# Encoder step with stick-breaking and latent attention, convolution, gating and MLPs

A Trainium2 kernel in Tile, and a series of changes to it. Each change is traced through the code, then its result is given.

The kernel keeps 384 tokens of activations in SBUF and streams weight chunks through a ring with 4 slots per tag, splitting each operand of most weight products into a high and a low F32R part so that three matmuls form one product. The even layer runs stick-breaking attention and a short convolution, the odd layer runs latent attention and a spatial gate, and MLPs use the same product helpers. PSUM is shared out by tag: 3 `mm` banks, 3 `at` banks and 2 `aux` banks. In the odd layer the PE queue follows program order from `manual_schedule` on, and the generators behind `spatial` and `fill` issue independent products in counted steps between the attention stages. Semaphores derived from the recorded reads and writes order the engines, and a tile gets its slot at its first write.

## The inputs

The reference program's inputs, by name, type and shape:

~~~text
x_prompt: float32 [1, 256, 1024]
x_sample: float32 [8, 16, 1024]
cache_sb_k: float32 [1, 8, 512, 8, 64]
cache_sb_v: float32 [1, 8, 512, 8, 64]
state_conv: float32 [1, 8, 2, 512]
cache_mla_ckv: float32 [1, 8, 512, 256]
cache_mla_kpe: float32 [1, 8, 512, 32]
mix_pre_g: float32 [2, 1024]
mix_post_g: float32 [2, 1024]
ffn_pre_g: float32 [2, 1024]
ffn_post_g: float32 [2, 1024]
even_w_in: float32 [1, 1024, 3072]
even_w_conv: float32 [1, 3, 512]
even_w_out: float32 [1, 1024, 1024]
odd_w_in: float32 [1, 1024, 1696]
sgu_ln_g: float32 [1, 512]
sgu_ln_b: float32 [1, 512]
sgu_w_s: float32 [1, 4, 128, 128]
sgu_b_s: float32 [1, 4, 128]
mla_q_norm_g: float32 [1, 384]
mla_kv_norm_g: float32 [1, 256]
mla_w_uq: float32 [1, 384, 768]
mla_w_uk: float32 [1, 8, 64, 256]
mla_w_uv: float32 [1, 8, 256, 64]
odd_w_out: float32 [1, 1024, 1024]
ffn_w_up: float32 [2, 1024, 4096]
ffn_w_down: float32 [2, 4096, 1024]
~~~

## The kernel

This version passes the check below. Parts that the changes do not touch are left out, as marked.

~~~python
from contextlib import ExitStack, nullcontext
import numpy as np
import concourse.bass as bass
import concourse.tile as tile
from concourse import mybir
from concourse._compat import with_exitstack
F32 = mybir.dt.float32
F32R = mybir.dt.float32r
AF = mybir.ActivationFunctionType
ALU = mybir.AluOpType
AX = mybir.AxisListType
P = 128
D = 1024
KT = D // P
TP, NB, TS = 256, 8, 16
TOK = TP + NB * TS
NT = TOK // P
PAST = 512
EPS = 1e-6
H = 8
NPAIR = H // 2
MLA_SCALE = 1.0 / float(np.sqrt(96.0))
BIG = -float(2.0 ** 100)
KL = PAST + TS
HK = KL // 2
RING = 2 * KL
G_MIX_PRE, G_MIX_POST, G_FFN_PRE, G_FFN_POST = 0, 2, 4, 6
SM_CONV, SM_QG, SM_KVG, SM_N = 64, 76, 79, 81
@with_exitstack
def encoder_step_kernel(ctx: ExitStack, tc: tile.TileContext, a):
# ... lines 31 to 33 left out
    const = ctx.enter_context(tc.tile_pool(name="const", bufs=1))
    res = ctx.enter_context(tc.tile_pool(name="res", bufs=1))
    ring = ctx.enter_context(tc.tile_pool(name="ring", bufs=4))
    wk = ctx.enter_context(tc.tile_pool(name="wk", bufs=1))
    ps = ctx.enter_context(tc.tile_pool(name="ps", bufs=1, space=bass.MemoryType.PSUM))
    def psum(tag):
        return ps.tile([P, 512], F32, name="ps_" + tag, tag=tag, bufs={"mm": 3, "at": 3, "aux": 2}[tag])
# ... lines 41 to 47 left out
    def load(name, dst):
        nc.sync.dma_start(out=dst, in_=a[name])
        return dst
    xall = res.tile([P, KT, TOK], F32, name="x")
    x = [xall[:, k, :] for k in range(KT)]
    XS = {}
    def new_xs():
        XS["h"] = [res.tile([P, TOK], F32R, name=f"xh{k}") for k in range(KT)]
        XS["l"] = [res.tile([P, TOK], F32R, name=f"xl{k}") for k in range(KT)]
    def xs(k):
        return XS["h"][k], XS["l"][k]
    small = const.tile([P, SM_N], F32, name="small")
    ones = const.tile([P, 512], F32, name="ones")
    vec.memset(ones, 1.0)
    nones = const.tile([P, 1], F32, name="nones")
    vec.memset(nones, -1.0)
    pones = ones[:, :P]
    ponesr = const.tile([P, P], F32R, name="ponesr")
    vec.tensor_copy(ponesr, pones)
    epst = const.tile([P, 1], F32, name="epst")
    vec.memset(epst, EPS)
    ident = const.tile([P, P], F32, name="ident")
    identr = const.tile([P, P], F32R, name="identr")
    def gain(i, k):
        return small[:, i * KT + k:i * KT + k + 1]
    def load_x(k0, k1, eng=None):
        (eng or nc.sync).dma_start(out=xall[:, k0:k1, :], in_=a["x"][:, k0:k1, :])
    load_x(0, 1, nc.scalar)
    load_x(1, 2, nc.scalar)
    nc.scalar.preload_act_table_set("natural_log_exp_and_others")
    def split_into(hi, lo, src, eng=vec):
        nc.scalar.copy(hi, src)
        eng.tensor_tensor(out=lo, in0=src, in1=hi.bitcast(F32), op=ALU.subtract)
    def raw_tile():
        return ring.tile([P, RING], F32, name="raw")
    def hi_tile():
        return ring.tile([P, RING], F32R, name="whi")
    def chunk(src, between=None, eng=vec):
        n = src.shape[-1]
        raw, hi, lo = raw_tile(), hi_tile(), ring.tile([P, RING], F32R, name="wlo")
# ... lines 88 to 101 left out
    def warm_up(*cols):
        scratch = psum("aux")
        for n in cols:
            mm(scratch[:, :n], pones, ones[:, :n], start=True, stop=True)
    keep = tc.keep_in_program_order
    def mm3(out, w, x_, start, stop):
        mm(out, w[0], x_[0], start=start, stop=False)
        mm(out, w[0], x_[1], start=False, stop=False)
        return mm(out, w[1], x_[0], start=False, stop=stop)
    def cut(pair, sl):
        return pair[0][:, sl], pair[1][:, sl]
    def rsqrt(out, src, n):
        act(out=out, in_=src, func=AF.Ln, scale=1.0 / n, bias=epst)
        act(out=out, in_=out, func=AF.Exp, scale=-0.5)
    def rstd_tokens(t, n):
# ... lines 117 to 119 left out
        r = wk.tile([P, NT], F32, name="r_tok")
        rsqrt(r, pt[:, :NT], n)
        return r
    def rstd_bcast(tiles, n, name, w=pones, after=None):
        pt = psum("aux")
        for j, t in enumerate(tiles):
            with tc.issue_after(after) if after and j == 0 else nullcontext():
                last = mm(pt[:, :TOK], w, t, start=(j == 0), stop=(j == len(tiles) - 1))
        if after:
            keep_warm(last.ins, 12)
        r = wk.tile([P, TOK], F32, name=name, tag="rpost" if name == "rkb" else name)
        rsqrt(r, pt[:, :TOK], n)
        return r
    def square_acc(acc, src, first, order=lambda ins: ins, eng=pool):
# ... lines 134 to 136 left out
        sq = wk.tile([P, TOK], F32, name="sq", tag="t15", bufs=4)
# ... lines 138 to 141 left out
    class OutNorm:
        def __init__(self, g_post):
            self.acc = wk.tile([P, TOK], F32, name="acc")
            self.g_post = g_post
            self.last = None
        def put(self, o, m, p_, after):
            if m < KT - 1:
                square_acc(self.acc, p_, m == 0)
            else:
                self.after = after
                self.last = wk.tile([P, TOK], F32, name="sql", tag="t15", bufs=4)
                self.last_square = act(out=self.last, in_=p_, func=AF.Square).ins
            vec.tensor_scalar(out=o[m], in0=p_, scalar1=gain(self.g_post, m), scalar2=None, op0=ALU.mult)
        def rstd(self):
            return rstd_bcast([self.acc, self.last], D, "rpost", after=self.after)
    class Norms:
        ORDER = ("t1 x1 h1 t2 x2 h2 l1 t3 x3 h3 l2 s1 t4 x4 h4 l3 s2 t5 x5 h5 l4 s3 t6 x6 h6 l5 s4 t7 x7 h7 l6 l7 a2 s5 a3 s6 "
                 "a4 s7 t0 x0 a5 s0 a6 a7 a0")
        def __init__(self, nrm, o, g_pre):
            self.o, self.g_pre = o, g_pre
            self.last_square = nrm and nrm.last_square
            if nrm:
                self.a0 = wk.tile([P, TOK], F32, name="a0", tag="t15", bufs=4)
                self.b0 = wk.tile([P, TOK], F32, name="b0", tag="t15", bufs=4)
# ... lines 166 to 170 left out
        def scale_o(self, k, eng):
            return eng.tensor_tensor(out=self.o[k], in0=self.o[k], in1=self.r, op=ALU.mult)
        def add_o(self, k, eng):
            return eng.tensor_tensor(out=x[k], in0=x[k], in1=self.o[k], op=ALU.add)
        def hi(self, k):
            return act(out=xs(k)[0], in_=x[k], func=AF.Copy, scale=gain(self.g_pre, k))
        def lo(self, k):
            h, l = xs(k)
            return stt(out=l, in0=x[k], scalar=gain(self.g_pre, k), in1=h.bitcast(F32), op0=ALU.mult, op1=ALU.subtract)
        def square_alone(self, k):
            if k == 1:
                self.acc = self.sq[k] = wk.tile([P, TOK], F32, name="acc")
            else:
                self.sq[k] = wk.tile([P, TOK], F32, name="sq", tag="t15", bufs=4)
            keep(act(out=self.sq[k], in_=x[k], func=AF.Square))
        def add_square(self, k):
            self.last_add = keep(tt(out=self.acc, in0=self.acc, in1=self.sq[k], op=ALU.add)).ins
# ... lines 188 to 225 left out
    def pre_rstd(acc):
        h = wk.tile([P, TOK], F32R, name="acch", tag="t15", bufs=4)
        l = wk.tile([P, TOK], F32R, name="accl", tag="t15", bufs=4)
        split_into(h, l, acc)
        return rstd_bcast([h, l], D, "rb", ponesr)
    later, begun = [], []
    def group(src, order, evac, norm=None, between=None, tags=("mm", "mm", "mm", "at"), fifth=None):
        pss = [psum(t) for t in tags]
        for i, c in enumerate(order):
# ... lines 235 to 255 left out
        def leave():
            for m, p_ in enumerate(pss):
                evac(m, p_[:, :TOK], ins.ins)
        wide["n"] = 4
        later.append(leave)
    def dense(src, mts, rhs, nk, evac, eng=vec, tag=None):
        for i, m in enumerate(mts):
            k0 = len(begun)
            if k0:
                p_, w = begun.pop()
                wide["n"] += 1
            else:
                p_ = psum(tag) if tag else psum_dense()
            for c in range(0, nk, KT):
                if not k0:
                    w = chunk(src[i] if nk <= KT else src[i, c // KT], eng=eng)
                for kk in range(k0, min(KT, nk)):
                    k = c + kk
                    ins = mm3(p_[:, :TOK], cut(w, slice(kk * P, (kk + 1) * P)), rhs(k), k == 0, k == nk - 1)
                    if i == 1 and k == nk // 2:
                        with tc.issue_after(ins.ins):
                            while later:
                                later.pop(0)()
            if i == 0 and later:
                later.append(lambda m=m, p_=p_, ins=ins: evac(m, p_[:, :TOK], ins.ins))
            else:
                evac(m, p_[:, :TOK], ins.ins)
    def token_major(src, evac):
        pss = [psum("mm") for _ in range(NT)]
        for c in range(KT // 2):
            w = chunk(src[c])
            for kk in range(2):
                k = 2 * c + kk
                h, l = xs(k)
                w_ = cut(w, slice(kk * 512, (kk + 1) * 512))
                for t in range(NT):
                    sl = slice(t * P, (t + 1) * P)
                    for j, (x_, y_) in enumerate(((h, w_[0]), (h, w_[1]), (l, w_[0]))):
                        mm(pss[t], x_[:, sl], y_, start=(k == 0 and j == 0), stop=(k == KT - 1 and j == 2))
                        if k == KT - 1 and j == 2:
                            evac(t, pss[t])
                        yield
    def out_proj(src, o, order, g_post, **kw):
        nrm = OutNorm(g_post)
        def evac(m, p_, after):
            nrm.put(o, m, p_, after)
        group(src[0], order, evac, **kw)
        wide["on"] = True
        dense(src[1], range(4, 8), xs, KT, evac)
        return nrm
    NF = 4 * KT
    LAST = 3
    def turn(k):
        pt = psum("aux")
        for t in range(NT):
            nc.tensor.transpose(out=pt[:, t * P:(t + 1) * P], in_=x[k][:, t * P:(t + 1) * P], identity=ident)
        nc.scalar.copy(x[k], pt[:, :TOK])
    def down_last(hp, hh, hl):
        gb = hp.tile([P, D], F32, name="gb")
        nc.sync.dma_start(out=gb, in_=a["g_last"])
        xt = xall.rearrange("p k (t c) -> p t k c", t=NT)
        pss = [[psum(tag) for tag in ("mm", "at")] for _ in range(NT)]
        def product(t, k, w, halves=range(2)):
            sl = slice(t * P, (t + 1) * P)
            for j in halves:
                out, hi, lo = pss[t][j], w[0][:, j * 512:(j + 1) * 512], w[1][:, j * 512:(j + 1) * 512]
                mm(out, hh[k][:, sl], hi, start=(k == 0), stop=False)
                mm(out, hh[k][:, sl], lo, start=False, stop=False)
                mm(out, hl[k][:, sl], hi, start=False, stop=(k == NF - 1))
        def finish(t):
            ss = wk.tile([P, 2], F32, name="ss", bufs=2)
            parts = []
            for j in range(2):
# ... lines 329 to 332 left out
                for i in range(2):
                    parts.append(wk.tile([P, 256], F32, name="part", tag="t15", bufs=4))
                    tt(out=parts[-1], in0=pss[t][j][:, i * 256:(i + 1) * 256],
                       in1=gb[:, j * 512 + i * 256:j * 512 + (i + 1) * 256], op=ALU.mult)
            r = wk.tile([P, 1], F32, name="r_last", bufs=2)
# ... lines 338 to 355 left out
    def mlp(layer, norm):
# ... lines 357 to 359 left out
        with tc.tile_pool(name=f"mlp{layer}", bufs=1) as hp:
            def up(m, p_, _):
                if not rbs:
                    rbs.append(pre_rstd(norm.acc))
                h_r = hp.tile([P, TOK], F32, name="h_r", bufs=2)
                stt(out=h_r, in0=p_, scalar=0.0, in1=rbs[0], op0=ALU.max, op1=ALU.mult)
                hh[m] = hp.tile([P, TOK], F32R, name=f"hh{m}")
                hl[m] = hp.tile([P, TOK], F32R, name=f"hl{m}")
                act(out=hh[m], in_=h_r, func=AF.Square)
                h2 = hp.tile([P, TOK], F32, name="h_2", bufs=2)
# ... lines 370 to 379 left out
            o = [wk.tile([P, TOK], F32, name="o0", tag="rqb")]
            o += [res.tile([P, TOK], F32, name=f"o{k}", tag=f"xl{k}") for k in range(1, KT)]
            def down(m, p_, after):
                nrm.put(o, m, p_, after)
# ... lines 384 to 387 left out
    def split_mix(k, src):
        split_into(XS["h"][k], XS["l"][k], src)
    def softplus(hp, z, n, out, order=None, **dims):
        e = hp.tile([P, 512], F32, name="sp_e", bufs=3)[:, :n]
# ... lines 392 to 397 left out
    def even_layer(norm):
        rbs = []
        with tc.tile_pool(name="even", bufs=1) as hp:
            o = [hp.tile([P, TOK], F32, name=f"o{k}") for k in range(KT)]
            q, k_ = o[:NPAIR], o[NPAIR:]
            v = [hp.tile([P, 512], F32, name=f"v{t}") for t in range(NT)]
# ... lines 404 to 413 left out
            def nothing():
                pass
# ... lines 416 to 425 left out
            with tc.issue_after(evacs[NPAIR - 1].ins):
                vec.tensor_copy(identr, ident)
                for n, w_ in (("sb_mask_new", 512), ("sb_mask", TOK), ("trin", P)):
                    m_ = load(n, hp.tile([P, 512], F32, name="sp_e", bufs=3)[:, :w_])
                    masks.append(hp.tile([P, w_], F32R, name=n, tag="wT" if w_ == 512 else n, bufs=2 if w_ == 512 else 1))
                    vec.tensor_copy(masks[-1], m_)
            trin = masks[2]
            bsel = load("bsel", hp.tile([P, NB], F32, name="bsel"))
            sel = load("sel", hp.tile([P, 64], F32, name="sel"))
            parm = load("parm", hp.tile([P, P], F32, name="parm"))
            def vev(t, p_):
                act(out=v[t], in_=p_, func=AF.Copy, scale=r[:, t:t + 1])
                pool.dma_start(out=a["o_sbv"][:, t, :], in_=v[t])
            for _ in token_major(a["w_v"], vev):
                pass
            def add_sums(z, sp, n, stop):
                h, l = (hp.tile([P, 512], F32R, name=i, bufs=2)[:, :n] for i in ("sph", "spl"))
                if n == 512:
                    h4, l4 = (i.rearrange("p (g b i) -> p g b i", g=NPAIR, b=NB) for i in (h, l))
                    split_into(h4, l4, sp, vec)
                else:
                    split_into(h, l, sp, vec)
                mm(z, trin, h, start=False, stop=False, skip_group_check=True)
                mm(z, trin, l, start=False, stop=stop, skip_group_check=True)
            spn = hp.tile([P, NB, H, TS], F32, name="spn")
            att = hp.tile([P, NPAIR, TOK], F32, name="att")
            cmix = hp.tile([P, 4, TOK], F32, name="cmix")
            qbd = hp.tile([P, NPAIR, NB, 32], F32, name="qbd")
# ... lines 454 to 459 left out
            NE = TP + 2 + NB * (TS + 2)
            cst = hp.tile([P, 4, NB + 1, 2], F32, name="cst")
            nc.sync.dma_start(out=cst, in_=a["conv_state"])
            csto = hp.tile([P, 4, NB + 1, 2], F32, name="csto")
            def views(t):
                return t[:, 0:TP + 2], t[:, TP + 2:NE].rearrange("p (b i) -> p b i", b=NB)
            ring_c = {}
            def conv(m, p_, _):
                j, part = m // 3, m % 3
                if part == 0:
                    g = hp.tile([P, TOK], F32, name="cv_g", tag="cv", bufs=5)
                    tt(out=g, in0=p_, in1=rb, op=ALU.mult)
                    ring_c["g"] = g
                elif part == 1:
                    u = hp.tile([P, TOK], F32, name="cv_u", tag="cv", bufs=5)
                    tt(out=u, in0=p_, in1=rb, op=ALU.mult)
                    ext = hp.tile([P, NE], F32, name="cv_e", tag="cv", bufs=5)
# ... lines 477 to 485 left out
                    y = hp.tile([P, NE], F32, name="cv_y", tag="cv", bufs=5)
                    n = NE - 2
                    def wc(i):
                        return small[:, SM_CONV + 3 * j + i:SM_CONV + 3 * j + i + 1]
# ... lines 490 to 500 left out
            def conv_products():
                for m in range(12):
                    p_, w = psum("mm"), chunk(a["w_conv_in"][m])
                    for k in range(KT):
                        w_, (h, l) = cut(w, slice(k * P, (k + 1) * P)), xs(k)
                        for j, (x_, y_) in enumerate(((w_[0], h), (w_[0], l), (w_[1], h))):
                            mm(p_[:, :TOK], x_, y_, start=(k == 0 and j == 0), stop=(k == KT - 1 and j == 2))
                            if k == KT - 1 and j == 2:
                                conv(m, p_[:, :TOK], None)
                            yield
            products = conv_products()
            def fill(n):
                for _ in zip(range(n), products):
                    pass
            init = hp.tile([P, NB], F32, name="init")
            nones128 = nones.broadcast_to([P, P])
            def new_scores():
                zs = []
                for e in range(2):
                    zs.append(psum("at"))
                    mm(zs[e], identr, masks[0], start=True, stop=False)
                for e in range(2):
                    rows = slice(e * 64, e * 64 + 64)
                    for p in range(NPAIR):
                        mm(zs[e][:, p * P:(p + 1) * P], k_[p][rows, TP:], q[p][rows, TP:], start=False,
                           stop=(p == NPAIR - 1))
                    softplus(hp, zs[e], 512, spn[:, :, e::2, :], "p (g b i) -> p b g i", g=NPAIR, b=NB)
                return zs
            def new_sums(zs):
                ws = []
                for e in range(2):
                    fill(5 * e)
                    add_sums(zs[e], spn[:, :, e::2, :].rearrange("p b g i -> p g b i"), 512, True)
                    ws.append(hp.tile([P, 512], F32, name="w", tag="cum", bufs=2))
                    act(out=ws[e], in_=zs[e], func=AF.Exp)
                return ws
            def new_bias():
                sps = hp.tile([P, P], F32, name="sps", tag="pm", bufs=2)
                vec.reduce_sum(sps, spn.rearrange("p b h i -> p (h i) b"), axis=AX.X)
                pi = psum("aux")
                mm(pi[:, :NB], sps, bsel, start=True, stop=True)
                vec.tensor_copy(init, pi[:, :NB])
            def new_values(ws):
                po = psum("aux")
                for e in range(2):
                    rows = slice(e * 64, e * 64 + 64)
                    for p in range(NPAIR):
                        h = 2 * p + e
                        mm(po[rows, p * P:(p + 1) * P], v[2][:, h * 64:h * 64 + 64], ws[e][:, p * P:(p + 1) * P],
                           start=True, stop=True, tile_position=(0, e * 64))
                nc.scalar.copy(att[:, :, TP:], po.rearrange("p (g t) -> p g t", g=NPAIR))
            kcs, vcs = {}, {}
            def load_past(to, name, b):
                to[b] = []
                for c in range(2):
                    to[b].append(hp.tile([P, 2, PAST], F32, name=name, tag="c", bufs=6))
                    nc.sync.dma_start(out=to[b][c], in_=a[name][b, :, 2 * c:2 * c + 2, :])
            def load_keys(b):
                if b < NB:
                    load_past(kcs, "sb_kT", b)
            def past_scores(b):
                kc = kcs.pop(b)
                z = psum("at")
                for p in range(NPAIR):
                    mm(z[32 * p:32 * p + 32, :], qbd[:, p, b, :], kc[p // 2][:, p % 2, :], start=True, stop=True,
                       tile_position=(0, 32 * p))
                load_past(vcs, "sb_v", b)
                return z
            def past_weights(b, z):
                sp = hp.tile([P, 512], F32, name="sp", bufs=2)
                softplus(hp, z, 512, sp)
                w = hp.tile([P, 512], F32, name="cum", bufs=2)
# ... lines 573 to 576 left out
            def past_turn(w):
# ... lines 578 to 580 left out
                wT = hp.tile([P, 512], F32, name="wT", bufs=2)
                nc.scalar.copy(wT, pt)
                return wT
            def past_values(b, wT):
                vc = vcs.pop(b)
                po = psum("aux")
                for k in range(4):
                    for p in range(NPAIR):
                        mm(po[32 * p:32 * p + 32, 0:P], wT[:, k * P + 32 * p:k * P + 32 * p + 32],
                           vc[k // 2][:, k % 2, p * P:(p + 1) * P], start=(k == 0), stop=(k == 3), tile_position=(0, 32 * p))
                pm = hp.tile([P, P], F32, name="pm", bufs=2)
                tt(out=pm, in0=po[:, :P], in1=parm, op=ALU.mult)
                return pm
            def past_add(b, pm):
                pa = psum("aux")
                mm(pa[:, :64], pm, sel, start=True, stop=True)
                dst = att[:, :, TP + b * 16:TP + (b + 1) * 16]
                tt(out=dst, in0=pa[:, :64].rearrange("p (g i) -> p g i", g=NPAIR), in1=dst, op=ALU.add)
            def prompt_mask():
                z = psum("at")
                mm(z[:, :TOK], identr, masks[1], start=True, stop=False)
                return z
            def prompt_scores(h, z):
                p, e = h // 2, h % 2
                rows = slice(e * 64, e * 64 + 64)
                mm(z[:, 0:256], k_[p][rows, 0:128], q[p][rows, 0:256], start=False, stop=False)
                mm(z[:, 256:384], k_[p][rows, 128:256], q[p][rows, 128:256], start=False, stop=True)
                sp = hp.tile([P, 512], F32, name="sp", bufs=2)[:, :TOK]
                softplus(hp, z[:, :TOK], TOK, sp)
                return z, sp
            def prompt_sums(z, sp):
                add_sums(z[:, :TOK], sp, TOK, False)
                mm(z[:, 128:256], nones128, sp[:, 256:384], start=False, stop=True, skip_group_check=True)
                w = hp.tile([P, TOK], F32, name="wp", bufs=3)
                act(out=w, in_=z[:, :TOK], func=AF.Exp)
                return w
            def prompt_values(p, ws):
                po = psum("aux")
                for t, (cols, src) in enumerate(((slice(0, 256), slice(0, 256)), (slice(128, 256), slice(256, 384)))):
                    for e in range(2):
                        h = 2 * p + e
                        mm(po[e * 64:e * 64 + 64, cols], v[t][:, h * 64:h * 64 + 64], ws[e][:, src], start=(t == 0),
                           stop=(t == 1), tile_position=(0, e * 64))
                nc.scalar.copy(att[:, p, :TP], po[:, :TP])
# ... lines 625 to 663 left out
            for k in (4, 5):
                spare = hp.tile([P, 2, 512], F32R, name="xs_e", tag="c", bufs=6)
# ... lines 666 to 672 left out
    def rope(hp, src, dst, rows):
        sw = wk.tile([P, TOK], F32, name="rp_s", tag="t15", bufs=4)
# ... lines 675 to 679 left out
    def odd_layer(norm):
        rbs = []
        with tc.tile_pool(name="odd", bufs=1) as hp, ExitStack() as ctx_odd:
            o = [hp.tile([P, TOK], F32, name=f"o{k}") for k in range(KT)]
            cs = hp.tile([P, 1024], F32, name="cs")
            for i, n in enumerate(("cos", "sin")):
                ring_t[n] = load(n, cs[:, i * TOK:(i + 1) * TOK])
            maskr = hp.tile([P, TOK], F32R, name="maskr")
            mask = hp.tile([P, PAST], F32, name="pr", bufs=2)[:, :TOK]
            nc.sync.dma_start(out=mask, in_=a["mla_mask"])
            qc = [hp.tile([P, TOK], F32, name=f"sg{i}") for i in range(3)]
            kv = [hp.tile([P, TOK], F32, name=f"kv{i}") for i in range(2)]
            kpe = hp.tile([P, TOK], F32, name="kpe")
            accq = wk.tile([P, TOK], F32, name="acc")
            acck = wk.tile([P, TOK], F32, name="acck", tag="t15", bufs=4)
            kz = []
            def lat(m, p_, _):
# ... lines 697 to 705 left out
                else:
                    kz.append(wk.tile([P, TOK], F32, name="kz", tag="t15", bufs=4))
                    tt(out=kz[0], in0=p_, in1=rb, op=ALU.mult)
            group(a["w_lat_r"], range(4), lat, norm, fifth=a["w_lat"][0])
            wide["on"] = True
            dense(a["w_lat"], range(4, 6), xs, KT, lat)
            rb, r = rbs
            wide["on"] = False
            ln = hp.tile([P, 1024], F32, name="ln")
            lng, lnb = load("ln_g", ln[:, :512]), load("ln_b", ln[:, 512:])
            vn01 = hp.tile([P, 1024], F32, name="vn01")
            vn = [vn01[:, :512], vn01[:, 512:], hp.tile([P, 512], F32, name="vn2")]
            def vev(t, p_):
                act(out=vn[t], in_=p_, func=AF.Copy, scale=r[:, t:t + 1])
            def layer_norm(t):
                st = hp.tile([P, 6], F32, name="bst", bufs=2)
                vec.bn_stats(st, vn[t])
                mv = hp.tile([P, 2], F32, name="bag", bufs=2)
                vec.bn_aggr(mv, st)
                rv = hp.tile([P, 1], F32, name="brv", bufs=2)
                rsqrt(rv, mv[:, 1:2], 1)
                stt(out=vn[t], in0=vn[t], scalar=mv[:, 0:1], in1=lng, op0=ALU.subtract, op1=ALU.mult)
                stt(out=vn[t], in0=vn[t], scalar=rv, in1=lnb, op0=ALU.mult, op1=ALU.add)
                if t == NT - 1:
                    pool.dma_start(out=a["o_sgu"], in_=vn[t])
            def steps(products):
                def go(n):
                    for _ in zip(range(n), products):
                        pass
                return go
            ctx_odd.enter_context(tc.manual_schedule(engines={mybir.EngineType.PE}))
            spatial = steps(token_major(a["w_sv"], vev))
            spatial(14)
            rqb = rstd_bcast([accq], 384, "rqb")
            spatial(4)
            rkb = rstd_bcast([acck], 256, "rkb")
            spatial(9)
            qch, qcl = [], []
            for c in range(3):
                g = small[:, SM_QG + c:SM_QG + c + 1]
                qch.append(hp.tile([P, TOK], F32R, name=f"qch{c}", tag=f"att{c}"))
                qcl.append(hp.tile([P, TOK], F32R, name=f"qcl{c}", tag=("att3", "sg3", "qx")[c]))
                stt(out=qc[c], in0=qc[c], scalar=g, in1=rqb, op0=ALU.mult, op1=ALU.mult)
                split_into(qch[c], qcl[c], qc[c])
            kvs = hp.tile([P, 1024], F32R, name="kvs", tag="qlh")
            kvh = [kvs[:, c * TP:(c + 1) * TP] for c in range(2)]
            kvl = [kvs[:, 512 + c * TP:512 + (c + 1) * TP] for c in range(2)]
            for c in range(2):
                stt(out=kv[c], in0=kv[c], scalar=small[:, SM_KVG + c:SM_KVG + c + 1], in1=rkb, op0=ALU.mult,
                    op1=ALU.mult)
                split_into(kvh[c], kvl[c], kv[c][:, :TP], vec)
            rope(hp, kz[0], kpe, P)
            vec.tensor_copy(maskr, mask)
            q8 = [o[h][:, :TP] for h in range(H)]
            k8 = hp.tile([P, NPAIR, 2, TP], F32, name="k8")
            pool.memset(k8[96:128, :, 0, :], 0.0)
            pool.memset(k8[0:32, :, 1, :], 0.0)
            for e, rows in enumerate((slice(64, 96), slice(32, 64))):
                nc.sync.dma_start(out=k8[rows, :, e, :],
                                  in_=kpe[rows, :TP].rearrange("p (g t) -> p g t", g=1).broadcast_to([32, NPAIR, TP]))
            for p in range(NPAIR):
                pool.memset(q8[2 * p][96:128, :], 0.0)
                pool.memset(q8[2 * p + 1][0:32, :], 0.0)
            qn = [o[2 * p][:, TP:] for p in range(NPAIR)]
            qst = hp.tile([96, NB, H, TS], F32R, name="qst")
            def ev(on_vec, out, src):
# ... lines 772 to 775 left out
            def qev(m, p_, _):
# ... lines 777 to 781 left out
                else:
                    qr = wk.tile([P, TOK], F32, name="qr", tag="t15", bufs=4)
                    act(out=qr, in_=p_, func=AF.Copy, scale=MLA_SCALE)
                    qp = hp.tile([P, PAST], F32, name="pr", bufs=2)[:, :TOK]
                    rope(hp, qr, qp, P)
                    qs = hp.tile([P, 2, P], F32R, name="qs", bufs=2)
# ... lines 788 to 797 left out
            def prompt_keys():
                w = chunk(a["w_ukc"], eng=vec)
                for p in range(NPAIR):
                    p_ = psum("at")
                    for c in range(2):
                        mm3(p_[:, :TP], cut(w, slice(c * 512 + p * P, c * 512 + (p + 1) * P)), (kvh[c], kvl[c]), c == 0,
                            c == 1)
                    vec.tensor_copy(k8[0:64, p, 0, :], p_[0:64, :TP])
                    nc.scalar.copy(k8[64:128, p, 1, :], p_[64:128, :TP])
            def queries(m0, m1):
                dense(a["w_uq"][m0:m1], range(m0, m1), lambda k: (qch[k], qcl[k]), 3, qev, vec, "at")
            kvn = hp.tile([P, 256], F32, name="kvn")
            def new_rows():
                p_ = psum("aux")
                for c in range(2):
                    nc.tensor.transpose(out=p_[:, c * P:(c + 1) * P], in_=kv[c][:, TP:], identity=ident)
                nc.scalar.copy(kvn, p_[:, :256])
            vt = [hp.tile([P, 512], F32, name=f"vt{t}") for t in range(2)]
            def prompt_latent_values():
                w = chunk(a["w_uv"], eng=vec)
                for t in range(2):
                    p_ = psum("at")
                    sl = slice(t * P, (t + 1) * P)
                    for c in range(2):
                        wv = cut(w, slice(c * 512, (c + 1) * 512))
                        mm(p_, kvh[c][:, sl], wv[0], start=(c == 0), stop=False)
                        mm(p_, kvh[c][:, sl], wv[1], start=False, stop=False)
                        mm(p_, kvl[c][:, sl], wv[0], start=False, stop=(c == 1))
                    nc.scalar.copy(vt[t], p_)
            ql = []
            def latent_queries():
                qlh = hp.tile([P, 2, NB, H, TS], F32R, name="qlh")
                qll = hp.tile([P, 2, NB, H, TS], F32R, name="qll")
                ql.extend((qlh, qll))
                w_uk = load("w_ukn", raw_tile()[:, :1024])
                for half in range(2):
                    banks = [psum("at"), psum("aux")]
                    for j in range(2):
                        p = 2 * half + j
                        for c in range(2):
                            for e, p_ in enumerate(banks):
                                rows = slice(e * 64, e * 64 + 64)
                                mm(p_[:, (2 * j + c) * P:(2 * j + c + 1) * P],
                                   w_uk[rows, p * 256 + c * P:p * 256 + (c + 1) * P], qn[p][rows, :], start=True, stop=True)
                    for e, p_ in enumerate(banks):
                        src = p_.rearrange("p (j q i) -> p j q i", j=2, i=TS)
                        hi, lo = (t.rearrange("p c b (g e) i -> p g e (c b) i", e=2)[:, 2 * half:2 * half + 2, e, :, :] for t in ql)
                        split_into(hi, lo, src)
            queries(4, 5)
            new_rows()
            spatial(9)
            queries(5, 6)
            spatial(6)
            queries(0, 2)
            spatial(9)
            queries(2, 4)
            spatial(9)
            prompt_keys()
            spatial(3)
            prompt_latent_values()
            spatial(72)
            latent_queries()
            qlh, qll = ql
            ol = [hp.tile([P, NB, H, TS], F32, name=f"ol{c}", tag=("ol", "cs")[c]) for c in range(2)]
            att = [hp.tile([P, TOK], F32, name=f"att{p}") for p in range(NPAIR)]
            heads = []
            def prompt_scores(h):
                p, e = h // 2, h % 2
                s = psum("at")
                mm(s[:, :TOK], identr, maskr, start=True, stop=False)
                mm(s[:, 0:128], q8[h][:, 0:128], k8[:, p, e, 0:128], start=False, stop=False)
                mm(s[:, 128:384], q8[h][:, 128:256], k8[:, p, e, :], start=False, stop=True)
                nm = hp.tile([P, 2], F32, name="nm", bufs=2)
                sm = hp.tile([P, 2], F32, name="sm", bufs=2)
                pr = hp.tile([P, TOK], F32, name="prp", bufs=2)
                qs = (slice(0, 128), slice(128, 384))
                for i in range(2):
                    vec.reduce_max(nm[:, i:i + 1], s[:, qs[i]], axis=AX.X, negate=True)
                for i in range(2):
                    act(out=pr[:, qs[i]], in_=s[:, qs[i]], func=AF.Exp, bias=nm[:, i:i + 1], accum_out=sm[:, i:i + 1])
                vec.reciprocal(sm, sm)
                for i in range(2):
                    vec.tensor_scalar(out=pr[:, qs[i]], in0=pr[:, qs[i]], scalar1=sm[:, i:i + 1], scalar2=None,
                                      op0=ALU.mult)
                return pr
            def prompt_weights(pr):
                pt = psum("aux")
                for i in range(3):
                    nc.tensor.transpose(out=pt[:, i * P:(i + 1) * P], in_=pr[:, i * P:(i + 1) * P], identity=ident)
                pT = hp.tile([P, TOK], F32, name="pTp", bufs=2)
                nc.scalar.copy(pT, pt[:, :TOK])
                heads.append(pT)
            def prompt_values(p):
                po = psum("aux")
                for t, (cols, src) in enumerate(((slice(0, 256), slice(0, 256)), (slice(128, 256), slice(256, 384)))):
                    for h in (2 * p, 2 * p + 1):
                        e = h % 2
                        mm(po[e * 64:e * 64 + 64, cols], vt[t][:, h * 64:h * 64 + 64], heads[h][:, src], start=(t == 0),
                           stop=(t == 1), tile_position=(0, e * 64))
                nc.scalar.copy(att[p][:, :TP], po[:, :TP])
# ... lines 898 to 907 left out
            def past_scores(b):
                if b % 2 == 0:
                    kst.append(rope_keys(b))
                raw, hi, lo = raw_tile(), hi_tile(), ring.tile([P, RING], F32R, name="wlo")
                r3 = raw.rearrange("p (c k) -> p c k", c=2)
                nc.sync.dma_start(out=r3[:, :, :PAST], in_=a["ckvT"][b])
                new = slice(TP + b * TS, TP + (b + 1) * TS)
                for c in range(2):
                    pool.tensor_copy(out=r3[:, c, PAST:], in_=kv[c][:, new])
                split_into(hi, lo, raw)
                s = (psum("mm"), psum("at"))
                mx = hp.tile([P, 2], F32, name="mx", bufs=2)
                for i in range(2):
                    for c in range(2):
                        ks = slice(c * KL + i * HK, c * KL + (i + 1) * HK)
                        mm(s[i][:, :HK], qlh[:, c, b, :, :], hi[:, ks], start=(c == 0), stop=False)
                        mm(s[i][:, :HK], qlh[:, c, b, :, :], lo[:, ks], start=False, stop=False)
                        mm(s[i][:, :HK], qll[:, c, b, :, :], hi[:, ks], start=False, stop=False)
                    mm(s[i][:, :HK], qst[:, b, :, :], kst[b // 2][:, b % 2, i * HK:(i + 1) * HK], start=False, stop=True)
                    vec.reduce_max(mx[:, i:i + 1], s[i][:, :HK], axis=AX.X)
                nm = hp.tile([P, 1], F32, name="nms", bufs=2)
                vec.reduce_max(nm, mx, axis=AX.X, negate=True)
                sm = hp.tile([P, 3], F32, name="sms", bufs=2)
                pr = hp.tile([P, PAST], F32, name="pr", bufs=2)
                pn = hp.tile([P, P], F32, name="pn", bufs=2)
                pool.memset(pn, 0.0)
                mine = pn[:, b * TS:(b + 1) * TS]
                act(out=pr[:, :HK], in_=s[0][:, :HK], func=AF.Exp, bias=nm, accum_out=sm[:, 0:1])
                act(out=pr[:, HK:], in_=s[1][:, :PAST - HK], func=AF.Exp, bias=nm, accum_out=sm[:, 1:2])
                act(out=mine, in_=s[1][:, PAST - HK:HK], func=AF.Exp, bias=nm, accum_out=sm[:, 2:3])
                rs = hp.tile([P, 1], F32, name="rss", bufs=2)
                vec.reduce_sum(rs, sm, axis=AX.X)
                vec.reciprocal(rs, rs)
                vec.tensor_scalar(out=mine, in0=mine, scalar1=rs, scalar2=None, op0=ALU.mult)
                scaled.append(vec.tensor_scalar(out=pr, in0=pr, scalar1=rs, scalar2=None, op0=ALU.mult).ins)
                return pr, pn
            scaled = []
            def past_weights(pr, pn):
                po = psum("aux")
                nc.tensor.transpose(out=po[:, 384:], in_=pn, identity=ident)
                pT = hp.tile([P, 640], F32, name="pT", bufs=2).rearrange("p (k j) -> p k j", k=5)
# ... lines 949 to 954 left out
            def past_values(b, po, pT):
                ck = raw_tile()[:, :1024].rearrange("p (k c) -> p k c", k=4)
                nc.sync.dma_start(out=ck, in_=a["ckv"][b])
                for c in range(2):
                    cs = slice(c * P, (c + 1) * P)
                    for k in range(5):
                        mm(po[:, cs], ck[:, k, cs] if k < 4 else kvn[:, cs], pT[:, k, :], start=(k == 0), stop=(k == 4))
                for c in range(2):
                    vec.tensor_copy(ol[c][:, b, :, :], po[:, c * P:(c + 1) * P].rearrange("p (h i) -> p h i", h=H))
            gates = []
            def gate_weights():
                bs = load("b_s", hp.tile([P, 4, P], F32, name="b_s"))
                ws = load("w_s", hp.tile([P, 1024], F32, name="w_s", tag="ln").rearrange("p (a g t) -> p a g t", a=2, g=4))
                keep(pool.affine_select(out=ws, in_=ws, pattern=[[0, 2], [0, 4], [1, P]], compare_op=ALU.is_ge,
                                        fill=0.0, base=0, channel_multiplier=-1))
                wb = ws[:, 1, :, :].rearrange("p g (b i) -> p g b i", b=NB)
                keep(pool.affine_select(out=wb, in_=wb, pattern=[[0, 4], [-TS, NB], [0, TS]], compare_op=ALU.is_ge,
                                        fill=0.0, base=0, channel_multiplier=1))
                gates.extend((ws, bs))
            us = []
            def gate(g):
                ws, bs = gates
                pg = psum("aux")
                for t in range(NT):
                    mm(pg[:, t * P:(t + 1) * P], vn[t][:, g * P:(g + 1) * P], ws[:, t // 2, g, :], start=True, stop=True)
                sg = wk.tile([P, TOK], F32, name="sg_t", tag="t15", bufs=4)
                tt(out=sg[:, :TP].rearrange("p (c t) -> p c t", c=2), in0=pg[:, :TP].rearrange("p (c t) -> p c t", c=2),
                   in1=bs[:, g:g + 1, :].broadcast_to([P, 2, P]), op=ALU.add)
                tt(out=sg[:, TP:].rearrange("p (b i) -> p b i", b=NB),
                   in0=pg[:, TP:TOK].rearrange("p (b i) -> p b i", b=NB),
                   in1=bs[:, g:g + 1, :TS].broadcast_to([P, NB, TS]), op=ALU.add)
                tt(out=us[g], in0=sg, in1=us[g], op=ALU.mult)
            def uev(g, p_, _):
                u = hp.tile([P, TOK], F32, name="sg_u", tag=f"sg{g}")
                tt(out=u, in0=p_, in1=rb, op=ALU.mult)
                us.append(u)
            def gate_products():
                for g in range(4):
                    p_, w = psum("mm"), chunk(a["w_su"][g])
                    for k in range(KT):
                        w_, (h, l) = cut(w, slice(k * P, (k + 1) * P)), xs(k)
                        for j, (x_, y_) in enumerate(((w_[0], h), (w_[0], l), (w_[1], h))):
                            mm(p_[:, :TOK], x_, y_, start=(k == 0 and j == 0), stop=(k == KT - 1 and j == 2))
                            if k == KT - 1 and j == 2:
                                uev(g, p_[:, :TOK], None)
                            yield
            fill = steps(gate_products())
            fill(14)
            past = [past_scores(0)]
            fill(4)
            past.append(past_scores(1))
            fill(18)
            pprobs = None
            for i in range(NB + 1):
                if i < 3:
# ... lines 1010 to 1015 left out
                if pprobs is not None:
                    prompt_weights(pprobs)
                pprobs = prompt_scores(i) if i < NB else None
                fill(10 if i < 2 else 8)
                if i < NB:
                    past_values(i, *parts)
                if i and i % 2 == 0:
                    prompt_values(i // 2 - 1)
                if i + 2 < NB:
                    past.append(past_scores(i + 2))
                if i >= 5:
                    gate(i - 5)
            pool.dma_start(out=a["o_kpe"], in_=kpe[0:32, :])
            for c in range(2):
                pool.dma_start(out=a["o_ckv"][:, c, :], in_=kv[c])
            w_uv = load("w_uv", raw_tile()[:, :1024])
            for p in range(NPAIR):
                po = psum("aux")
                for c in range(2):
                    for e in range(2):
# ... lines 1036 to 1042 left out
            for k in range(KT):
                split_mix(k, us[k] if k < 4 else att[k - 4])
            nrm = out_proj((a["w_out_o_r"], a["w_out_o"]), o, range(4), G_MIX_POST + 1)
            return Norms(nrm, o, G_FFN_PRE + 1)
# ... lines 1047 to 1052 left out
def _lay(w):
    kt, mt = w.shape[0] // P, w.shape[1] // P
    return w.reshape(kt, P, mt, P).transpose(2, 1, 0, 3).reshape(mt, P, kt * P)
def _rows(w, n):
    kt = w.shape[0] // P
    return w.reshape(kt // n, n, P, w.shape[1]).transpose(0, 2, 1, 3).reshape(kt // n, P, n * w.shape[1])
def _arrays(i):
# ... lines 1060 to 1112 left out
    c["w_s"] = np.stack([wsT, np.tile(wsT[:TS, :, :TS], (NB, 1, NB))], 1)
# ... lines 1114 to 1125 left out
    c["sb_mask_new"] = np.where(np.tile(block, (1, 4)), 0.0, BIG).astype(f)
# ... lines 1127 to 1130 left out
    pos = np.concatenate([np.arange(TP), np.tile(PAST + np.arange(TS), NB)]).astype(f)
# ... lines 1132 to 1134 left out
    c["cos"] = np.tile(cos, (8, 1))
    c["sin"] = np.tile(np.concatenate([-sin, sin], 0), (4, 1))
    return {n: np.ascontiguousarray(v) for n, v in c.items()}
_OUTS = {"o_y": (NT, P, D), "o_sbk": (P, NPAIR, TOK), "o_sbv": (P, NT, 512), "o_conv": (P, 4, NB + 1, 2),
         "o_ckv": (P, 2, TOK), "o_kpe": (32, TOK), "o_sgu": (P, 512)}
def kernel(**inputs):
# ... lines 1141 to 1145 left out
    for n, v in arrays.items():
        aps[n] = nc.dram_tensor("in_" + n, v.shape, mybir.dt.from_np(v.dtype), kind="ExternalInput").ap()
    for n, s in _OUTS.items():
        aps[n] = nc.dram_tensor("out_" + n, s, F32, kind="ExternalOutput").ap()
# ... lines 1150 to 1166 left out
~~~

## The check

Each version is built for the chip and then run in the instruction-level simulator with its race detector on. The run must end, and the outputs must be finite and agree with the reference within bounds. A version can fail by a data race (a PSUM bank conflict among them), a semaphore race, a deadlock, NaN or inf, wrong values, a read of memory that it has not written, or a refusal by the build. The simulator fills memory that was never written with NaN and refuses most reads of bytes that still belong to an earlier tile. Tile gives a tile its slot at its first write; tiles of one tag take their slots in the order in which the code first writes them, while other ready work may be reordered; a deadlock over slots is found when the kernel is built.

## Change 1, to the kernel above

~~~diff
--- before.py
+++ after.py
@@ -843,17 +843,15 @@
                         src = p_.rearrange("p (j q i) -> p j q i", j=2, i=TS)
                         hi, lo = (t.rearrange("p c b (g e) i -> p g e (c b) i", e=2)[:, 2 * half:2 * half + 2, e, :, :] for t in ql)
                         split_into(hi, lo, src)
-            queries(4, 5)
+            queries(NPAIR, 6)
             new_rows()
             spatial(9)
-            queries(5, 6)
-            spatial(6)
             queries(0, 2)
             spatial(9)
-            queries(2, 4)
+            queries(2, NPAIR)
             spatial(9)
             prompt_keys()
-            spatial(3)
+            spatial(6)
             prompt_latent_values()
             spatial(72)
             latent_queries()
@@ -999,11 +997,11 @@
                                 uev(g, p_[:, :TOK], None)
                             yield
             fill = steps(gate_products())
-            fill(14)
+            fill(9)
             past = [past_scores(0)]
-            fill(4)
+            fill(6)
             past.append(past_scores(1))
-            fill(18)
+            fill(21)
             pprobs = None
             for i in range(NB + 1):
                 if i < 3:
@@ -1016,15 +1014,15 @@
                 if pprobs is not None:
                     prompt_weights(pprobs)
                 pprobs = prompt_scores(i) if i < NB else None
-                fill(10 if i < 2 else 8)
+                if i >= 5:
+                    gate(i - 5)
                 if i < NB:
                     past_values(i, *parts)
                 if i and i % 2 == 0:
                     prompt_values(i // 2 - 1)
                 if i + 2 < NB:
                     past.append(past_scores(i + 2))
-                if i >= 5:
-                    gate(i - 5)
+                fill(10 if i < 2 else 8)
             pool.dma_start(out=a["o_kpe"], in_=kpe[0:32, :])
             for c in range(2):
                 pool.dma_start(out=a["o_ckv"][:, c, :], in_=kv[c])
~~~

The change merges the first two `queries` calls, resizes several `spatial` and `fill` counts, and moves `gate(i - 5)` ahead of `past_values` with `fill` at the end of the loop body. Two things are to be checked: whether `pg` can get an `aux` bank while `po` is held for `past_values`, and whether `gate_products` has appended `us[g]` before each `gate(g)` reads it.

The tag `aux` has 2 banks. For `i` from 5 to 7, `po` takes one when `pn` is transposed into `po[:, 384:]` and keeps it until `past_values` copies it into `ol`. `prompt_weights` puts `pt` in the other, read only by `nc.scalar.copy(pT, pt[:, :TOK])`. That copy needs one of 2 `pTp` slots; `prompt_values` reads the heads in pairs at even `i`, so at most one earlier head is still held. The copy therefore waits for no matmul behind `pg`. It frees the bank, `pg` takes it, and the two additions into `sg` free it again.

`gate_products` needs 8 * 3 = 24 steps per `g`, and `uev` appends `us[g]` before the 24th yield. The opening fills give 9 + 6 + 21 = 36, and iterations 0 to 4 add 10 + 10 + 8 + 8 + 8 = 44. Before `gate(0)` there are 80 steps against 24 needed, before `gate(1)` 88 against 48, before `gate(2)` 96 against 72, and before `gate(3)` all 96.

The earlier `spatial` calls sum to 60 of 72, so `spatial(72)` issues the last 12 and every `vev`.

Verdict: it passes the check.

Result: the version passed the check.

## Change 2, on top of change 1

~~~diff
--- before.py
+++ after.py
@@ -735,11 +735,11 @@
                 return go
             ctx_odd.enter_context(tc.manual_schedule(engines={mybir.EngineType.PE}))
             spatial = steps(token_major(a["w_sv"], vev))
-            spatial(14)
+            spatial(6)
             rqb = rstd_bcast([accq], 384, "rqb")
             spatial(4)
             rkb = rstd_bcast([acck], 256, "rkb")
-            spatial(9)
+            spatial(11)
             qch, qcl = [], []
             for c in range(3):
                 g = small[:, SM_QG + c:SM_QG + c + 1]
@@ -851,7 +851,7 @@
             queries(2, NPAIR)
             spatial(9)
             prompt_keys()
-            spatial(6)
+            spatial(9)
             prompt_latent_values()
             spatial(72)
             latent_queries()
~~~

The change shortens the first `spatial` run, lengthens the one after `rkb`, and lengthens the one between `prompt_keys` and `prompt_latent_values`. Two things are to be checked: whether the `whi` and `wlo` slots suffice for the `queries` chunks while `token_major` holds a chunk across them in PE order, and whether `accq` is complete, with an `aux` bank available, when `rstd_bcast` reads it.

One `token_major` chunk covers 2 * 3 * 3 = 18 steps, so chunks are taken at steps 1, 19, 37 and 55. The running count is 21 at `queries(NPAIR, 6)`, 30 at `queries(0, 2)`, 39 at `queries(2, NPAIR)`, 48 at `prompt_keys` and 57 at `prompt_latent_values`. One `token_major` chunk is held across each call. Every other earlier chunk has its last matmul ahead of the next chunk's first one in PE order, and step 36 ends chunk 1 before step 37 takes chunk 2. Of 4 `whi` and 4 `wlo` slots, one is held and three come free. `spatial(72)` issues the remaining 15 steps.

`dense(a["w_lat"], range(4, 6), xs, KT, lat)` empties `later` at `i == 1` and evacuates its second block itself, so every call of `lat` precedes the first `spatial`. The eight moved steps do not touch `accq`; the recorded dependency makes the matmul in `rstd_bcast` wait for its writes. Those steps write `mm` banks only. `rqb` and `rkb` each need one of 2 `aux` banks, freed when the `AF.Ln` activation has read `pt`, which needs no later matmul.

Verdict: it passes the check.

Result: the version passed the check.

## Change 3, on top of change 1

~~~diff
--- before.py
+++ after.py
@@ -735,7 +735,7 @@
                 return go
             ctx_odd.enter_context(tc.manual_schedule(engines={mybir.EngineType.PE}))
             spatial = steps(token_major(a["w_sv"], vev))
-            spatial(14)
+            spatial(6)
             rqb = rstd_bcast([accq], 384, "rqb")
             spatial(4)
             rkb = rstd_bcast([acck], 256, "rkb")
@@ -830,19 +830,16 @@
                 qll = hp.tile([P, 2, NB, H, TS], F32R, name="qll")
                 ql.extend((qlh, qll))
                 w_uk = load("w_ukn", raw_tile()[:, :1024])
-                for half in range(2):
-                    banks = [psum("at"), psum("aux")]
-                    for j in range(2):
-                        p = 2 * half + j
+                for p in range(NPAIR):
+                    p_ = psum("at" if p else "aux")
+                    for e in range(2):
+                        rows = slice(e * 64, e * 64 + 64)
                         for c in range(2):
-                            for e, p_ in enumerate(banks):
-                                rows = slice(e * 64, e * 64 + 64)
-                                mm(p_[:, (2 * j + c) * P:(2 * j + c + 1) * P],
-                                   w_uk[rows, p * 256 + c * P:p * 256 + (c + 1) * P], qn[p][rows, :], start=True, stop=True)
-                    for e, p_ in enumerate(banks):
-                        src = p_.rearrange("p (j q i) -> p j q i", j=2, i=TS)
-                        hi, lo = (t.rearrange("p c b (g e) i -> p g e (c b) i", e=2)[:, 2 * half:2 * half + 2, e, :, :] for t in ql)
-                        split_into(hi, lo, src)
+                            mm(p_[:, (2 * e + c) * P:(2 * e + c + 1) * P], w_uk[rows, p * 256 + c * P:p * 256 + (c + 1) * P],
+                               qn[p][rows, :], start=True, stop=True)
+                    src = p_.rearrange("p (e q i) -> p e q i", e=2, i=TS)
+                    hi, lo = (t[:, :, :, 2 * p:2 * p + 2, :].rearrange("p c b e i -> p e (c b) i") for t in ql)
+                    split_into(hi, lo, src)
             queries(NPAIR, 6)
             new_rows()
             spatial(9)
@@ -851,7 +848,7 @@
             queries(2, NPAIR)
             spatial(9)
             prompt_keys()
-            spatial(6)
+            spatial(9)
             prompt_latent_values()
             spatial(72)
             latent_queries()
~~~

The change moves `spatial` steps later and regroups `latent_queries` into one PSUM bank per head pair, holding both row halves. Two things are to be checked: whether the products of both `e` row halves can share the bank `p_` without collision or lost values, and whether the `raw`, `whi` and `wlo` slots serve every `queries` chunk while `token_major` holds its own.

For `p` = 0, `p_ = psum("at" if p else "aux")` is one [P, 512] F32 tile: 2 KiB per partition, a single bank. Its products come as `e` = 0 into columns 0-127 and 128-255, then `e` = 1 into 256-383 and 384-511. The stationary operand `w_uk[rows, ...]` lies on partitions 0-63 for `e` = 0 and 64-127 for `e` = 1, and each output spans all 128 partitions.

The second and third products share no bytes, and no wait orders them; they are merely consecutive on PE. The Trainium skill ("TensorE: Matmul & The Clock Gate", "PSUM — Partial Sum Buffer") states that matmuls in different row groups run concurrently, and that different row tiles may not access one bank at the same time, which software must prevent. Disjoint columns do not help. The two writes collide in the `aux` bank.

The ring is not at fault. The step counts 19, 28, 37, 46 and 55 leave one `token_major` chunk held across each call, against 4 slots per tag, and `w_uk` is requested after `spatial(72)` issues the last 17 steps.

Verdict: it fails with a data race.

Result: the version failed with a data race.

~~~text
PsumBankConflict: PSUM bank conflict (core 0): PE WRITE(ps_aux_5095) and the earlier PE WRITE(ps_aux_5095) both use PSUM bank 1, partitions 0-31, and nothing orders them: the earlier instruction is PE instruction #2921 and engine PE is only synchronized with PE instructions through #2875. PSUM collision: two Tensor Engine matmuls from different row tiles (stationary operands at SBUF partitions 0 and 64, tiling mode 64x128) write the same PSUM bank quadrant (partitions 0-127 and 0-127) without ordering. The PE array runs different row tiles of one tiling mode concurrently; on trn2 this is NRT error 1004 (PSUM_COLLISION) at 4 or more fp32 columns per matmul and silently wrong sums at 1-2 columns. Order the two with a semaphore wait, or put them on different banks. (neuron-cc's scheduler fences such pairs, in a pass concourse does not run; Tile serializes the accesses to each PSUM bank.)
[cut]
~~~

## Change 4, on top of change 2

~~~diff
--- before.py
+++ after.py
@@ -830,19 +830,16 @@
                 qll = hp.tile([P, 2, NB, H, TS], F32R, name="qll")
                 ql.extend((qlh, qll))
                 w_uk = load("w_ukn", raw_tile()[:, :1024])
-                for half in range(2):
-                    banks = [psum("at"), psum("aux")]
-                    for j in range(2):
-                        p = 2 * half + j
+                for p in range(NPAIR):
+                    p_ = psum("at" if p else "aux")
+                    for e in range(2):
+                        rows = slice(e * 64, e * 64 + 64)
                         for c in range(2):
-                            for e, p_ in enumerate(banks):
-                                rows = slice(e * 64, e * 64 + 64)
-                                mm(p_[:, (2 * j + c) * P:(2 * j + c + 1) * P],
-                                   w_uk[rows, p * 256 + c * P:p * 256 + (c + 1) * P], qn[p][rows, :], start=True, stop=True)
-                    for e, p_ in enumerate(banks):
-                        src = p_.rearrange("p (j q i) -> p j q i", j=2, i=TS)
-                        hi, lo = (t.rearrange("p c b (g e) i -> p g e (c b) i", e=2)[:, 2 * half:2 * half + 2, e, :, :] for t in ql)
-                        split_into(hi, lo, src)
+                            mm(p_[:, (2 * e + c) * P:(2 * e + c + 1) * P], w_uk[rows, p * 256 + c * P:p * 256 + (c + 1) * P],
+                               qn[p][rows, :], start=True, stop=True)
+                    src = p_.rearrange("p (e q i) -> p e q i", e=2, i=TS)
+                    hi, lo = (t[:, :, :, 2 * p:2 * p + 2, :].rearrange("p c b e i -> p e (c b) i") for t in ql)
+                    split_into(hi, lo, src)
             queries(NPAIR, 6)
             new_rows()
             spatial(9)
~~~

The change regroups `latent_queries` so that each head pair fills one PSUM bank with both row halves, split by one `split_into` per pair. Two things are to be checked: whether the products of both `e` row halves can share the bank `p_` without collision or lost values, and whether the `hi` and `lo` views put each column block of `p_` at its own head of `qlh` and `qll`.

The loop over `e` now sits inside one tile `p_`, and `rows = slice(e * 64, e * 64 + 64)` selects partitions 0-63 and then 64-127 of `w_uk` and `qn[p]`. Each product contracts over 64 rows, so the two values of `e` use two row tiles of the PE array. Both write 128 partitions of the same 2 KiB bank, in column blocks `2 * e + c`. For `p` = 0 that bank has tag `aux`.

`start=True` clears written-bits rather than data, and each block has a single matmul, so the flags lose nothing. The order is the trouble: block 1 (`e` = 0, `c` = 1) is directly followed by block 2 (`e` = 1, `c` = 0). They have no common bytes, and no wait orders them. The Trainium skill's page "PSUM — Partial Sum Buffer" leaves it to software to keep different row tiles out of one bank at one time. Nothing here does so, and the writes collide.

The views hold: `q` in `src` counts `c * 8 + b`, matching `(c b)`, and `2 * p:2 * p + 2` selects head `2 * p + e`.

Verdict: it fails with a data race.

Result: the version failed with a data race.

~~~text
PsumBankConflict: PSUM bank conflict (core 0): PE WRITE(ps_aux_5095) and the earlier PE WRITE(ps_aux_5095) both use PSUM bank 1, partitions 0-31, and nothing orders them: the earlier instruction is PE instruction #2921 and engine PE is only synchronized with PE instructions through #2877. PSUM collision: two Tensor Engine matmuls from different row tiles (stationary operands at SBUF partitions 0 and 64, tiling mode 64x128) write the same PSUM bank quadrant (partitions 0-127 and 0-127) without ordering. The PE array runs different row tiles of one tiling mode concurrently; on trn2 this is NRT error 1004 (PSUM_COLLISION) at 4 or more fp32 columns per matmul and silently wrong sums at 1-2 columns. Order the two with a semaphore wait, or put them on different banks. (neuron-cc's scheduler fences such pairs, in a pass concourse does not run; Tile serializes the accesses to each PSUM bank.)
[cut]
~~~
